# A change to a kernel

A Trainium2 kernel in raw Bass. Each change is traced through the code before it is run; then its result is given, and at the end why.

## The inputs

From the reference program:

~~~python
D_MODEL = 2048
BATCH = 1
SEQ = 128
DEPTH = 1
DEC_BATCH = 1
DEC_SEQ = 512
PAST_LEN = 128
GRID_W = 64
N_MOD = 6
EPS = 1e-6
GLA_HEADS = 4
GLA_DK = D_MODEL // 16
GLA_DV = D_MODEL // 8
GLA_KW = GLA_HEADS * GLA_DK
GLA_VW = GLA_HEADS * GLA_DV
GLA_RANK = 16
GLA_TAU = 16.0
GLA_CHUNK = 64
SWA_HEADS = 16
SWA_KV_HEADS = 4
SWA_GROUP = SWA_HEADS // SWA_KV_HEADS
SWA_HEAD_DIM = 64
SWA_QW = SWA_HEADS * SWA_HEAD_DIM
SWA_KVW = SWA_KV_HEADS * SWA_HEAD_DIM
WINDOW = 128
SWA_BLOCK = 128
ROPE_BASE = 10000.0
N_EXPERTS = 16
EXPERT_FF = D_MODEL // 2
CAPACITY_FACTOR = 2
IN_WIDTHS = (GLA_KW, GLA_KW, GLA_VW, GLA_VW, GLA_RANK, GLA_RANK, SWA_QW, SWA_KVW, SWA_KVW, D_MODEL, D_MODEL)
IN_DIM = 2 * GLA_KW + 2 * GLA_VW + 2 * GLA_RANK + SWA_QW + 2 * SWA_KVW + 2 * D_MODEL
kernel_name = 'hybrid_gla_swa_ec_diffusion_step'
~~~

The reference program's inputs, by name, type and shape:

~~~text
x_prompt: float32 [1, 128, 2048]
x_sample: float32 [1, 512, 2048]
state_gla_fwd: float32 [1, 1, 4, 128, 256]
state_gla_bwd: float32 [1, 1, 4, 128, 256]
cache_k: float32 [1, 1, 128, 4, 64]
cache_v: float32 [1, 1, 128, 4, 64]
c: float32 [1, 2048]
c_ctx: float32 [2048]
w_mod: float32 [1, 2048, 12288]
b_mod: float32 [1, 12288]
g_norm1: float32 [1, 2048]
w_in: float32 [1, 2048, 8736]
w_dec_f: float32 [1, 16, 512]
b_dec_f: float32 [1, 512]
w_dec_b: float32 [1, 16, 512]
b_dec_b: float32 [1, 512]
g_gla: float32 [1, 1024]
attn_sink: float32 [1, 16]
w_branch_a: float32 [1, 1024, 2048]
w_branch_b: float32 [1, 1024, 2048]
w_out: float32 [1, 2048, 2048]
g_norm2: float32 [1, 2048]
w_router: float32 [1, 2048, 16]
w_exp_gate: float32 [1, 16, 2048, 1024]
w_exp_up: float32 [1, 16, 2048, 1024]
w_exp_down: float32 [1, 16, 1024, 2048]
g_final: float32 [2048]
~~~

## The kernel

This version passes the check below. Parts that the changes do not touch are left out, as marked.

~~~python
from contextlib import ExitStack
import numpy as np
import concourse.bass as bass
from concourse import mybir
F32 = mybir.dt.float32
F32R = mybir.dt.float32r
I32 = mybir.dt.int32
U32 = mybir.dt.uint32
ALU = mybir.AluOpType
ACT = mybir.ActivationFunctionType
AX = mybir.AxisListType
ds = bass.ds
P = 128
D = 2048
KT = D // P
LAT, CTX = 512, 128
TOK = LAT + CTX
NT = TOK // P
EPS = 1e-6
BANK = 512
GH, GK, GV, RANK = 4, 128, 256, 16
# ... lines 22 to 27 left out
NE, FF = 16, 1024
FT = FF // P
CAP_L = 2 * LAT // NE
CAP_C = 2 * CTX // NE
CAP = CAP_L + CAP_C
COL_GV = 2 * GH * GK
COL_GR = COL_GV + GH * GV
COL_GA = COL_GR + GH * GV
COL_SQ = COL_GA + 2 * RANK
COL_SKV = COL_SQ + SH * HD
COL_GATE_A = COL_SKV + 2 * SKV * HD
COL_GATE_B = COL_GATE_A + D
GA_TILES = 3
SLOTS = 4
SLOT = 2048
# ... lines 43 to 60 left out
EXP_G = 3 * 8
X1_BANKS = (5, 6, 7, 2, 3, 4)
XW = D + 16
PLACE = (0, 3, 1, 4, 2)
ROWS = 3 * 16
ESLOTS = 8
TA, TB = 3 * P, TOK - 3 * P
# ... lines 68 to 71 left out
SP = 4
AHEAD = 3
P_A = 0
P_GATE = P_A + 9 * KT
P_OUT = P_GATE + 4 * 48
MOD_ROWS = [[r for r in range(48) if 3 + 24 * (r // 24) + r % 24 * 21 // 24 == k] for k in range(48)]
GATE_PIECES = ((0, KT), (KT, 8), (KT + 8, KT), (2 * KT + 8, 8))
P_EXP = P_OUT + 4 * KT
# ... lines 80 to 92 left out
    before = np.where(i[None, :] >= i[:, None], 0.0, -1e30)
    after = np.where(i[None, :] <= i[:, None], 0.0, -1e30)
# ... lines 95 to 108 left out
U_PLACE = [(5, 0, 3, 0), (6, 0, 4, 0), (5, 1, 3, 0), (6, 1, 4, 0), (5, 0, 7, 3), (6, 0, 8, 4), (5, 1, 7, 3),
           (6, 1, 8, 4), (5, 0, 9, 7)]
TILE_AT = ({4: 0, 0: 1, 1: 2, 2: 3, 3: 4}, {4: 0, 3: 1, 2: 2, 1: 3, 0: 4})
class Chain:
    def __init__(self, eng, sem):
        self.eng, self.sem, self.base, self.n = eng, sem, 0, 0
    def step(self, ins):
        ins.then_inc(self.sem, 1)
        self.n += 1
        self.eng.wait_ge(self.sem, self.base + self.n)
# ... lines 119 to 126 left out
def build(nc, T):
# ... lines 128 to 145 left out
    with ExitStack() as ctx:
        def sb(name, shape, dt=F32):
            return ctx.enter_context(nc.sbuf_tensor(name, shape, dt))
        def sem(name):
            return ctx.enter_context(nc.semaphore(name))
        ps = ctx.enter_context(nc.psum_tensor("ps", [P, 8, BANK], F32))
        cst = sb("cst", [P, C_END])
        ring = sb("ring", [P, SLOTS, SLOT])
        hT = sb("hT", [P, KT, TOK])
        ar_at = nc.sbuf_base
        ar = sb("ar", [P, 30288])
# ... lines 157 to 172 left out
        def area(at, *dims):
            n = int(np.prod(dims))
            v = ar[:, at:at + n]
            if len(dims) == 2:
                v = v.rearrange("p (a b) -> p a b", a=dims[0])
            if len(dims) == 3:
                v = v.rearrange("p (a b c) -> p a b c", a=dims[0], b=dims[1])
            return v
        def split_area(name, at, *dims):
            return nc.alloc_sbuf_tensor_at(name, [P, *dims], F32R, offset=ar_at + 4 * at)
        def hT_area(at, n):
            return hT[:, :, :].rearrange("p k t -> p (k t)")[:, at:at + n]
# ... lines 185 to 188 left out
        first_w = area(2560, 4, SLOT)
        second_w = [area(10752 + SLOT * q, SLOT) for q in range(3)] + [first_w[:, 0, :]]
# ... lines 191 to 218 left out
        Sbuf = [area(17920, GRP * BANK), area(17920 + GRP * BANK, GRP * BANK), area(14848, GRP * BANK)]
        pT = area(22016, 2, 4 * BANK)
        last_S = [area(27264 + BANK * i, BANK) for i in range(2)]
# ... lines 222 to 229 stand in the diff
        mrow = area(27216, NT, BANK)
        mtmp = [area(12800 + BANK * b, BANK) for b in range(5)]
        x1 = area(0, NT, D)
# ... lines 233 to 251 left out
        tkI = area(27616, 16)
        aff_sums = area(27632, NT, 16)
        flip = cst[0:CAP_L, C_FLIP:C_FLIP + CAP_L]
# ... lines 255 to 265 stand in the diff
        y_part = ring[0:CAP, 3, :]
        last_rows, last_prompt = area(XW, D), area(XW + 6912, D)
        tkP = area(27712, 1)
        s_cst = sem("consts_loaded")
# ... lines 270 to 276 stand in the diff
        s_condT, s_condS, s_cond0, s_bg, s_eps = (sem("cond_transposed"), sem("cond_silu"), sem("cond_cleared"),
                                                  sem("cond_bias_copied"), sem("eps_set_then_squares_by_dve"))
        s_mT_rd, first_high = sem("mod_rows_read"), sem("first_weights_high")
# ... lines 280 to 312 left out
        af_e, af_r, af_tr, af_cp, tk_d, tk_tr, tk_cp = (sem("aff_exp"), sem("aff_rows"), sem("aff_transposed"),
                                                        sem("aff_copied"), sem("topk"), sem("topk_transposed"), sem("topk_ready"))
        gi_cp, xs_ld, xs_tr = sem("gather_index"), sem("xs_then_last_rows_gathered"), sem("xs_transposed")
        hd_s, hd_r, hd_tr, hd_cp, ye_r, ye_st = (
# ... lines 317 to 324 left out
        def gate_split(sp, n, q, lo, hi):
            first = GATE_PIECES[q][0]
            def mod_sums(k):
                dve = sp.eng
                for r in MOD_ROWS[first + k]:
                    m, kk = r // 4, r % 4
                    part, row, g = m // 4, r % KT, G_GATE + mod_place(m)
                    v = ring[:, g % SLOTS, kk * BANK:(kk + 1) * BANK]
                    if kk == 0:
# ... lines 334 to 343 left out
                    if kk == 3:
                        dve.wait_ge(z_rd, n * 96 + (2 * GH + 32 * part + 2 * row + 3))
                        dve.sem_inc(slot_used, 1)
            sp.pieces(P_GATE + first, n * 48, lambda k: G_GATE + gate_place((first + k) // 4), n * 6,
                      (hT, oT, hT, swT)[q], lo, hi, mod_sums)
        def gate1_rows(dve, i, k):
            for at, place in enumerate(GATE1_AT):
# ... lines 351 to 364 left out
                if row % 4 == 3:
                    dve.wait_ge(m1_add, 2 * at + 3)
                    dve.sem_inc(slot_used, 1)
        def out_pieces(sp, eng, n, lo, hi):
            if lo == 0:
                eng.wait_ge(mT_ld, 16 * 3)
            sp.pieces(P_OUT, n * KT, G_OUT, n, hT, lo, min(hi, 12))
# ... lines 372 to 390 left out
        def copy_pT(act, u):
            for i, _ in enumerate(unit_keys(units[u][0])[1]):
# ... lines 393 to 396 left out
                act.activation(pT_of(u, i), ps[:, turned_bank(n), :], ACT.Copy).then_inc(pt_cp, 1)
        def copy_o(act, u):
            t, g = units[u]
            act.wait_ge(pv_pe, u + 1)
            act.activation(swT[:, 2 * g:2 * g + 2, t * P:(t + 1) * P],
                           ps[:, 6, 0:2 * P].rearrange("p (c q) -> p c q", c=2), ACT.Copy).then_inc(pv_cp, 1)
        def parts(*places):
            return [(k, ps[:, b, at * CAP:(at + n) * CAP].rearrange("p (k t) -> p k t", k=n)) for k, b, at, n in places]
        xs_parts = parts((0, 0, 0, 6), (6, 1, 0, 6), (12, 2, 0, 4))
        first_xs_parts = parts((0, 4, 0, 6), (6, 5, 0, 6), (12, 6, 0, 4))
        hid_parts = parts((0, 2, 0, 4), (4, 3, 0, 4))
        def bank_done(eng, done, before, b, last):
            if b < 4:
                eng.wait_ge(done, before * 4 + (b + 1))
            else:
                eng.wait_ge(piece_used, last + (SP + 1))
        class Split:
            def __init__(self, eng, high):
                self.eng, self.high = eng, high
            def pieces(self, first, turn, granule, gturn, src, lo, hi, beside=None):
                for k in range(lo, hi):
                    s, g = (first + k) % SP, granule(k) if callable(granule) else granule + k // 4
                    raw = ring[:, g % SLOTS, :].rearrange("p (k n) -> p k n", k=4)[:, k % 4, :]
                    if self.high:
# ... lines 421 to 435 stand in the diff
                s, raw = k % SP, first_w[:, k // 4, (k % 4) * BANK:(k % 4 + 1) * BANK]
                if self.high:
# ... lines 438 to 474 stand in the diff
        @block.sync
        def _(sync):
            def load(g, src, dst=None):
                first, turn = g
                s = first % SLOTS
                sync.wait_ge(slot_used, first + turn + 1)
                sync.sem_inc(loads_issued, 1)
                out = ring[:, s, :] if dst is None else dst(ring[:, s, :])
                sync.dma_start(out, src).then_inc(slot_ready[s], 16)
# ... lines 484 to 505 left out
            for at, (kind, i) in enumerate(CHUNK_ORDER):
                block, j = loaded[kind] // 4, loaded[kind] % 4
                loaded[kind] += 1
                col = (0, BANK, 2 * BANK, 3 * BANK, COL_GR, COL_GR + BANK, COL_SKV, COL_SQ, COL_SQ + BANK)[i]
                if kind == "W":
                    load((G_A + at, 0), w_in[:, 4 * j:4 * j + 4, col:col + BANK], k4)
                else:
                    load((G_A + at, 0), w_mod[:, 4 * j:4 * j + 4, 2 * D + block * BANK:2 * D + (block + 1) * BANK], k4)
            with sync.Fori(0, 4) as n:
                for j in range(12):
                    w, at = (w_a, w_b)[j // 6], j % 6
                    if at < 4:
                        src = w_in[:, 4 * at:4 * at + 4, ds(n * BANK + (COL_GATE_A, COL_GATE_B)[j // 6], BANK)]
                    else:
                        src = w[:, 4 * (at - 4):4 * (at - 4) + 4, ds(n * BANK, BANK)]
                    load((G_GATE + gate_place(j), n * 24), src, k4)
# ... lines 522 to 526 left out
            def expert(e, j):
                sync.wait_ge(piece_ready, e * EXP_G + (P_EXP + j + 1 - ESLOTS))
                sync.sem_inc(loads_issued, 1)
                at, out = ds(e, 1), exp_slot[j % ESLOTS]
                if j < 16:
                    src = (w_eg, w_eu)[j // 8][at, j % 8, :, :, :].squeeze(0)
                    sync.dma_start(k2(out), src).then_inc(exp_ready[j % ESLOTS], 16)
                else:
                    sync.dma_start(out, w_ed[at, :, j - 16, :].squeeze(0)).then_inc(exp_ready[j % ESLOTS], 16)
            sync.wait_ge(slot_used, SLOTS + G_OUT + 16)
            for j in range(2):
                expert(0, j)
            sync.wait_ge(piece_used, SP + P_EXP)
# ... lines 540 to 553 left out
        def _(pool):
            pool.dma_start(cst[:, 0:P], T["consts"][:, 0:P]).then_inc(rows_ld, 16)
            for at, src in ((0, T["c"][0]), (KT, T["c_ctx"]), (2 * KT, T["b_mod"][0, 0:2 * D]), (4 * KT, T["g_norm1"][0])):
                rows = src.rearrange("(k p) -> k p", p=P)
                pool.dma_start(cond[at:at + rows.shape[0], :], rows).then_inc(rows_ld, 16)
            def mod_load(dst, who, part, s, n=P):
                pool.dma_start(dst, row_bcast(mod_dram[who, part * D:(part + 1) * D], n)).then_inc(s, 16)
# ... lines 561 to 580 left out
            pool.wait_ge(piece_used, SP + 4 * KT)
            def load_state(s):
                h, dr = s // 2, s % 2
                src = T["state_gla_bwd" if dr else "state_gla_fwd"][0, 0, h]
                pool.dma_start(state_in[dr][h % 2], src).then_inc(st_ld[dr][h % 2], 16)
# ... lines 586 to 616 left out
            for n in range(4):
                if n:
# ... lines 619 to 622 left out
                    pool.sem_inc(mT_free, 1)
                mod_sum(n, 0)
                if n == 3:
                    pool.wait_ge(piece_ready, P_GATE + 3 * 48 + GATE_PIECES[3][0])
                    for i in range(3):
                        pool.dma_start(hT[:, 4 * i:4 * i + 4, :], mT_dram[:, 4 * i:4 * i + 4, :]).then_inc(mT_ld, 16)
# ... lines 629 to 690 left out
            def gather(col):
                pool.tensor_copy(gidx[:, :], col).then_inc(gi_cp, 1)
# ... lines 693 to 707 left out
            pool.wait_ge(slot_used, SLOTS + G_OUT + 16)
            pool.dma_start(gfin, row_bcast(T["g_final"])).then_inc(gf_ld, 16)
            def add_rows(e):
                pool.wait_ge(ye_r, e + 2)
                pool.sem_inc(loads_issued, 1)
# ... lines 713 to 715 left out
                pool.sem_inc(ye_free, 1)
            with pool.Fori(0, NE - 2) as e:
# ... lines 718 to 721 left out
                pool.sem_inc(loads_issued, 1)
# ... lines 723 to 740 left out
            for t in range(2, NT):
                pool.wait_ge(piece_ready, (NE - 1) * EXP_G + (P_EXP + 16 + t - 2 + 1))
# ... lines 743 to 758 left out
        def _(pe):
            def slot(first, turn):
                s = first % SLOTS
                pe.wait_ge(slot_ready[s], turn * 16 + 16 * (first // SLOTS + 1))
                return ring[:, s, :]
            pe.sem_inc(slot_used, SLOTS)
            pe.sem_inc(piece_used, SP)
# ... lines 766 to 778 left out
            def first_granules(section, upto):
                nonlocal n_first
                while n_first < 4 * section + upto:
# ... lines 782 to 793 left out
                    mm.then_inc(slot_used, 1)
# ... lines 795 to 816 left out
            def gate1_sum(i, bank, lo):
# ... lines 818 to 820 left out
                for q in range(4):
                    mm = pe.matmul(ps[32 * q:32 * q + 32, bank, lo:lo + 2 * P], gate1_ones,
                                   gate1_acc[i][:, q // 2, q % 2 * 2 * P:(q % 2 + 1) * 2 * P],
                                   start=True, stop=True, skip_group_check=True)
                mm.then_inc(s_mT, 1)
            def product(first, turn, n_k, bank_free, done, between=None, first_order=None, lo=0, hi=None):
                for k in range(lo, n_k if hi is None else hi):
                    s = (first + k) % SP
                    pe.wait_ge(piece_ready, turn + (first + k + 1))
# ... lines 830 to 838 stand in the diff
                    if between is not None:
                        between(k)
            def product_T(first, turn, bank_free, done, between=None):
                for k in range(KT):
                    s = (first + k) % SP
                    pe.wait_ge(piece_ready, turn + (first + k + 1))
# ... lines 845 to 862 stand in the diff
            def with_modulation(section, i):
                first_granules(section, 4 if section == SECTIONS else GRANULES_BY[i])
                if i == (1 if section == SECTIONS else 2):
# ... lines 866 to 871 left out
            product_T(P_A, 0, lambda b: pe.wait_ge(pj_ev, b + 1), pj_pe, lambda k: with_modulation(k // 4 + 1, k % 4))
            product_T(P_A + KT, 0, lambda b: pe.wait_ge(pj_ev, NT + b + 1), pj_pe, with_shift)
# ... lines 874 to 876 left out
            for k0 in range(0, KT, GA_TILES):
                for bank, lo, n in ((6, 0, LAT), (7, LAT, CTX)):
                    for k in range(k0, min(k0 + GA_TILES, KT)):
                        at = 2 * RANK * (k - k0)
                        mm = pe.matmul(ps[at:at + 2 * RANK, bank, 0:n], gaw[:, k, :], hT[:, k, lo:lo + n],
                                       start=(k0 == 0), stop=(k + GA_TILES >= KT))
            mm.then_inc(ga_pe, 1)
            def z_products(h):
# ... lines 885 to 889 left out
                for dr in range(2):
                    w = wdec[:, dr, h * GK:(h + 1) * GK]
                    pe.matmul(ps[:, 6 + dr, :], w, gaT[:, 0:LAT], start=True, stop=True)
                    mm = pe.matmul(ps[:, 5, dr * CTX:(dr + 1) * CTX], w, gaT[:, LAT:TOK],
                                   start=True, stop=True, skip_group_check=True)
                mm.then_inc(z_pe, 1)
            for i in (2, 3):
# ... lines 897 to 906 left out
                product(P_A + KT * i, 0, KT, bank_free, pj_pe, with_decays)
# ... lines 908 to 919 left out
            def intra_products(s, part):
# ... lines 921 to 923 left out
                for t in ((0, 1, 2, 3), (4,))[part]:
                    mm = pe.matmul(ps[:, 3, (t % 4) * P:(t % 4 + 1) * P], xk[:, t * P:(t + 1) * P],
                                   xq[:, t * P:(t + 1) * P], start=True, stop=True, skip_group_check=True)
# ... lines 927 to 929 left out
            def state_products(s, lo, hi):
                h, dr = s // 2, s % 2
                for u in range(lo, hi):
# ... lines 933 to 935 left out
                    bank, half, _, freed = U_PLACE[u]
# ... lines 937 to 942 left out
                    pe.matmul(ps[:, bank, half * GV:(half + 1) * GV],
                              ks2[dr][row:row + CH, at * P:(at + 1) * P], gv[row:row + CH, t, h * GV:(h + 1) * GV],
                              start=True, stop=True, skip_group_check=True).then_inc(u_pe, 1)
# ... lines 946 to 1066 left out
            for u, (t, g) in enumerate(units):
                _, blocks = unit_keys(t)
                first = first_block[u]
# ... lines 1070 to 1163 left out
            def x1_transposes(c, t):
                i = NT * c + t
                pe.wait_ge(x1_sc, i + 1)
                bank = X1_BANKS[i % 6]
                if i < 6:
                    if bank < NT:
                        pe.wait_ge(wo_rd, 4 * NT + bank + 1)
# ... lines 1171 to 1178 left out
            def logits(c):
# ... lines 1180 to 1183 left out
                for bank, lo, hi in ((1, LAT, TOK + 2), (0, 0, LAT)):
                    for g in range(4):
                        mm = pe.matmul(ps[32 * g:32 * g + 32, bank, 0:hi - lo], wrt[:, 4 * c + g, :], x1T[c][:, g, lo:hi],
                                       start=(c == 0), stop=(c == 3), skip_group_check=True)
                    if bank == 0 or c == 3:
# ... lines 1189 to 1232 left out
            def xs_transposes(lo, hi, done, bank=0):
                v = xs[0:CAP, 0:D].rearrange("r (g p k) -> r g k p", g=8, k=2)
                for k in range(lo, hi):
                    mm = pe.transpose(ps[:, bank + k // 6, (k % 6) * CAP:(k % 6 + 1) * CAP], v[:, k // 2, k % 2, :],
                                      ident[0:CAP, 0:CAP])
                mm.then_inc(done, 1)
            def hid_transposes(half):
                for k in range(4):
                    col = (4 * half + k) * P
                    mm = pe.transpose(ps[:, 2 + half, k * CAP:(k + 1) * CAP], hid[0:CAP, col:col + P], ident[0:CAP, 0:CAP])
                mm.then_inc(hd_tr, 1)
            pe.wait_ge(af_cp, 1)
            for i, (lo, hi, done) in enumerate(((0, 6, tk_tr), (6, 12, xs_first), (12, KT, xs_tr))):
                pe.wait_ge(n2_h, i + 1)
                xs_transposes(lo, hi, done, 4)
            def expert_pe(e, last):
                def gate_up(j, n, kks):
# ... lines 1250 to 1260 stand in the diff
                    pe.wait_ge(piece_ready, e * EXP_G + (P_EXP + j + 1))
                    if j < 15:
                        gate_up(j, (0, 1), (0, 1)).then_inc(piece_used, 1)
                    else:
                        gate_up(j, (0,), (0, 1)).then_inc(up_half, 1)
                        gate_up(j, (1,), (0, 1)).then_inc(piece_used, 1)
# ... lines 1267 to 1271 left out
                    xs_transposes(0, 12, xs_first)
                pe.wait_ge(hd_r, 2 * e + 2)
                hid_transposes(1)
# ... lines 1275 to 1296 stand in the diff
            with pe.Fori(0, NE - 1) as e:
                expert_pe(e, False)
            expert_pe(NE - 1, True)
        @block.scalar
        def _(act):
            ch = Chain(act, act_step)
            def x_copies(t):
                for q in range(4):
                    act.wait_ge(h_tr, 4 * t + q + 1)
                    act.activation(hT[:, 4 * q:4 * q + 4, t * P:(t + 1) * P],
                                   ps[:, q, :].rearrange("p (k t) -> p k t", k=4), ACT.Copy).then_inc(h_cp, 1)
# ... lines 1308 to 1315 left out
            def mod_rows(section):
                act.wait_ge(slot_used, SLOTS + 4 * section + 4)
                act.activation(modrow[:, 0, :], ps[:, 7, :], ACT.Copy).then_inc(mr_a, 1)
# ... lines 1319 to 1333 left out
            def gate1_copy(i, bank, lo):
# ... lines 1335 to 1337 left out
                act.activation(modc[:, 0:2 * P], ps[:, bank, lo:lo + 2 * P], ACT.Copy).then_inc(mc_ev, 1)
            def mod_sum(n, part):
                act.wait_ge(s_mT, n * 3 + (13 + part))
                act.wait_ge(mc_st, n * 96 + (128 + 32 * part))
                act.activation(modc[:, 0:2 * P], ps[:, 7, 0:2 * P], ACT.Copy).then_inc(mc_ev, 1)
# ... lines 1343 to 1349 left out
            for i, dst in enumerate((gqT, gkT)):
                if i:
# ... lines 1352 to 1356 left out
                    act.activation(modrow[:, 0, :], ps[:, 7, :], ACT.Copy).then_inc(mr_a, 1)
# ... lines 1358 to 1362 left out
                for b in range(4):
                    bank_done(act, pj_pe, i, b, P_A + KT * i + KT - 1)
                    act.activation(dst[:, b, 0:TA], ps[:, b, 0:TA], ACT.Copy).then_inc(pj_ev, 1)
                bank_done(act, pj_pe, i, 4, P_A + KT * i + KT - 1)
# ... lines 1367 to 1371 left out
            act.activation(gaT[0:n, 0:LAT], ps[0:n, 6, :], ACT.Copy).then_inc(ga_ev, 1)
            act.activation(gaT[0:n, LAT:TOK], ps[0:n, 7, 0:CTX], ACT.Copy).then_inc(ga_ev, 1)
# ... lines 1374 to 1398 left out
            def key_copies(s, part):
# ... lines 1400 to 1403 left out
                act.activation(ks2[s % 2][:, lo:lo + n], ps[:, 4, 0:n], ACT.Copy).then_inc(kt_cp, 1)
# ... lines 1405 to 1409 left out
            for i in range(2):
# ... lines 1411 to 1418 left out
                else:
                    act.wait_ge(piece_used, SP + P_A + KT * 4 - 2)
                    gla_exps(0)
                for b in range(NT):
                    bank_done(act, pj_pe, 2 + i, b, P_A + KT * (2 + i) + KT - 1)
                    act.activation(gv[:, b, i * BANK:(i + 1) * BANK], ps[:, b, :], ACT.Copy).then_inc(pj_ev, 1)
# ... lines 1425 to 1444 left out
            for c in range(3):
                for k in range(AHEAD, KT):
# ... lines 1447 to 1450 left out
                    if c and 0 <= b < NT:
                        act.wait_ge(gr_tr, (c - 1) * NT + b + 1)
                        act.activation(oT[:, 4 * (c - 1):4 * c, b * P:(b + 1) * P],
                                       ps[:, 5 + b % 2, :].rearrange("p (k t) -> p k t", k=4), ACT.Copy).then_inc(gr_cp, 1)
# ... lines 1455 to 1462 left out
            for b in range(NT):
# ... lines 1464 to 1466 left out
                act.activation(kd[:, :, 0, :], kp, ACT.Copy).then_inc(k_dup, 1)
                act.activation(kd[:, :, 1, :], kp, ACT.Copy).then_inc(k_dup, 1)
                if b == NT - 1:
                    act.activation(krow_out, ps[:, b, 0:SKV * HD], ACT.Copy).then_inc(k_dup, 1)
                act.activation(svr[:, b, :], ps[:, b, SKV * HD:2 * SKV * HD], ACT.Copy).then_inc(pj_ev, 1)
            for k in range(AHEAD, KT):
# ... lines 1473 to 1475 left out
                if k >= 6 and k % 3 == 0:
                    g = (k - 6) // 3
                    act.wait_ge(k_tr, g + 1)
                    act.activation(skT[:, g, 0:LAT], ps[:, 6, :], ACT.Copy).then_inc(k_cp, 1)
                    act.activation(skT[:, g, LAT:TOK + P], ps[:, 7, 0:2 * P], ACT.Copy).then_inc(k_cp, 1)
            for i in range(2):
# ... lines 1482 to 1487 left out
                for b in range(4):
                    bank_done(act, pj_pe, 7 + i, b, P_A + KT * (7 + i) + KT - 1)
                    act.activation(swT[:, 4 * i + b, 0:TA], ps[:, b, 0:TA], ACT.Copy).then_inc(pj_ev, 1)
                bank_done(act, pj_pe, 7 + i, 4, P_A + KT * (7 + i) + KT - 1)
                act.activation(swT[:, 4 * i:4 * i + 4, TA:TOK], ps[:, 4:6, :].rearrange("p b (c t) -> p (b c) t", c=2),
                               ACT.Copy).then_inc(pj_ev, 1)
# ... lines 1494 to 1518 left out
            def merged_copy(n, b):
                act.wait_ge(mt_pe, n * NT + (b + 1))
                act.activation(mTc[:, :, b * P:(b + 1) * P],
                               ps[:, 5 + b % 3, :].rearrange("p (k t) -> p k t", k=4), ACT.Copy).then_inc(mt_cp, 1)
            def gates_act(n, first, last):
# ... lines 1524 to 1529 left out
                for q in (0, 2):
# ... lines 1531 to 1534 left out
                    if q == 0 and not first:
# ... lines 1536 to 1578 left out
            for c in range(4):
                to = x1T[c][:, :, TOK:TOK + 2] if c < 3 else kept
                a = act.activation(to, shifts[:, 4 * c:4 * c + 4, :], ACT.Copy)
            ch.step(a)
            act.sem_inc(n2_cp, 1)
            def copy_x1T(c):
                for t in range(NT):
                    i = NT * c + t
                    act.wait_ge(n2_tr, i + 2)
                    act.activation(x1T[c][:, :, t * P:(t + 1) * P],
                                   ps[:, X1_BANKS[i % 6], :].rearrange("p (k t) -> p k t", k=4), ACT.Copy).then_inc(n2_cp, 1)
# ... lines 1590 to 1593 left out
            act.activation(x1T[3][:, :, TOK:TOK + 2], kept[:, :, :], ACT.Copy)
# ... lines 1595 to 1598 left out
            act.activation(lgT[:, LAT:TOK + 2], ps[:, 1, 0:CTX + 2], ACT.Copy).then_inc(lg_cp, 1)
            act.wait_ge(lg_pe, 5)
            act.activation(lgT[:, 0:LAT], ps[:, 0, :], ACT.Copy).then_inc(lg_cp, 1)
            act.wait_ge(af_e, 1)
            act.activation(aff[:, 0, 0:NT], aff[:, 0, 0:NT], ACT.Exp).then_inc(af_e, 1)
            act.wait_ge(x1_st, 16 * 4)
# ... lines 1605 to 1627 stand in the diff
                    act.wait_ge(ye_r, NE)
                    junk = ps[:, 4:8, :]
                else:
                    act.wait_ge(hd_cp, 2 * NE)
# ... lines 1632 to 1635 left out
            def expert_act(e, last):
                split_expert(e, AHEAD, 13)
                act.wait_ge(piece_used, e * EXP_G + (SP + P_EXP + 8))
# ... lines 1639 to 1660 left out
                split_expert(e, 20, EXP_G)
# ... lines 1662 to 1665 left out
            for n in range(4):
                act.wait_ge(hd_r, 2 * NE + n + 1)
                act.activation(ps[0:CAP, n, :], ye[0:CAP, n * BANK:(n + 1) * BANK], ACT.Square,
                               accum_out=part[0:CAP, n, 0:1]).then_inc(hd_h, 1)
            act.wait_ge(hd_cp, 2 * NE + 1)
            act.activation(part[0:CAP, 1, 1:2], part[0:CAP, 0, 1:2], ACT.Sqrt, scale=1.0 / D,
                           bias=epsb[0:CAP, :]).then_inc(hd_h, 1)
        @block.vector
        def _(dve):
# ... lines 1675 to 1679 left out
            dve.sem_inc(pj_ev, NT)
            dve.sem_inc(gt_dve, NT)
            dve.sem_inc(wo_rd, NT)
            dve.sem_inc(gr_cp, 2)
            dve.sem_inc(mt_cp, 1)
            dve.sem_inc(mT_free, 1)
            dve.sem_inc(ye_free, 1)
            dve.sem_inc(ye_r, 1)
# ... lines 1688 to 1711 left out
            def shift(section):
                dve.wait_ge(slot_used, SLOTS + 4 * (SECTIONS + section) + 4)
# ... lines 1714 to 1741 left out
            for section in range(SECTIONS):
# ... lines 1743 to 1750 left out
                if section == 2:
                    dve.wait_ge(piece_ready, P_A + KT + 12)
# ... lines 1753 to 1819 left out
            def state_chain(s, lo, hi):
# ... lines 1821 to 1824 left out
                for u in range(lo, hi):
                    c = order[u]
                    bank, half, made, _ = U_PLACE[u]
# ... lines 1828 to 1837 left out
                    src, dst = (8, 9) if u == 1 else (u - 2, u - 1)
# ... lines 1839 to 1842 left out
            def out_copies(h):
                for i, b in enumerate((2, 1, 0)):
# ... lines 1845 to 1847 left out
                    src = ps[:, b, 0:n * GV].rearrange("p (t v) -> p t v", t=n)
# ... lines 1849 to 1915 left out
            def softmax_front(u):
# ... lines 1917 to 1928 left out
                dve.tensor_tensor(sf[:, 3, :], sf[:, 0, :], sink[:, GRP * g:GRP * g + GRP], ALU.subtract).then_inc(sc_mx, 1)
# ... lines 1930 to 2034 left out
            dve.tensor_tensor(a0, a0, a1[:, :, 0:1].to_broadcast([P, NT, NE]), ALU.subtract).then_inc(af_e, 1)
# ... lines 2036 to 2040 left out
            dve.tensor_copy(affT[0:ROWS, 0:2 * P], ps[0:ROWS, 5, 0:2 * P]).then_inc(af_cp, 1)
            dve.wait_ge(af_cp, 1)
# ... lines 2043 to 2058 left out
            first, turned = tkT[0:CAP_L, :, 0:NE], ps[0:CAP_L, 6, 0:2 * NE].rearrange("p (v c) -> p v c", v=2)
            ch.step(dve.tensor_tensor(tkD[0:CAP_L], first, turned, ALU.subtract))
# ... lines 2061 to 2067 left out
            dve.tensor_copy(idxT[CAP_L:CAP, 0:NE], tkT[CAP_L:CAP, 1, 2 * NE:]).then_inc(tk_cp, 1)
            ch.step(dve.tensor_scalar(tkP[0:CAP_C, :], ps[0:CAP_C, 7, 2 * ROWS + ROWS - 1:3 * ROWS], -float(LAT), None, ALU.add))
            dve.memset(idxT[:, NE:NE + 1], 0).then_inc(tk_cp, 1)
            dve.wait_ge(tk_cp, 2)
# ... lines 2072 to 2097 stand in the diff
            dve.wait_ge(br_ld, 64)
            dve.wait_ge(ga_is, 1)
            low_expert(0, 0, 2)
            dve.wait_ge(xs_ld, 16)
            norm_xs(0, 768)
# ... lines 2103 to 2112 stand in the diff
                r = stat[:, NT + t:NT + t + 1]
                ch.step(dve.reciprocal(r, r))
                dve.scalar_tensor_tensor(yrow[t], yrow[t], r, gfin, ALU.mult, ALU.mult).then_inc(y_r, 1)
            def last_expert_dve(e):
# ... lines 2117 to 2120 left out
                dve.wait_ge(up_half, e + 1)
                hid_product(0)
                dve.wait_ge(piece_used, e * EXP_G + (SP + P_EXP + 16))
# ... lines 2124 to 2133 left out
                low_expert(e, 23, EXP_G)
# ... lines 2135 to 2141 left out
                for n in range(4):
                    cols = slice(n * BANK, (n + 1) * BANK)
                    dve.wait_ge(up_half, NE + n + 1)
# ... lines 2145 to 2154 left out
                dve.wait_ge(hd_h, 2 * NE + 4)
                dve.tensor_reduce(part[0:CAP, 0, 1:2], part[0:CAP, :, 0:1].rearrange("p c t -> p t c"), AX.X, ALU.add)\
                   .then_inc(hd_cp, 1)
                dve.wait_ge(hd_h, 2 * NE + 5)
# ... lines 2159 to 2163 left out
            def expert_dve(e):
# ... lines 2165 to 2169 left out
                dve.wait_ge(up_half, e + 1)
                hid_product(0)
                dve.wait_ge(piece_used, e * EXP_G + (SP + P_EXP + 16))
                hid_product(1)
                low_hid(e, 0)
# ... lines 2175 to 2184 stand in the diff
                dve.wait_ge(g2_ld, 32)
                dve.wait_ge(ye_free, e + 1)
                dve.scalar_tensor_tensor(ye[0:CAP, :], ps[0:CAP, 4:8, :].rearrange("p b n -> p (b n)"),
# ... lines 2188 to 2196 left out
def kernel(**inputs):
# ... lines 2198 to 2202 left out
    T = {name: nc.dram_tensor(name, a.shape, F32, kind="ExternalInput").ap() for name, a in arrays.items()}
    for name, shape in OUTS:
        T[name] = nc.dram_tensor(name, shape, F32, kind="ExternalOutput").ap()
# ... lines 2206 to 2208 left out
~~~

## The check

Each version is built for the chip and then run in the instruction-level simulator with its race detector on. The run must end, and the outputs must be finite and agree with the reference within bounds. A version can fail by a data race, a semaphore race, a deadlock, NaN or inf, wrong values, a read of memory that it has not written, or a refusal by the build. The simulator fills memory that was never written with NaN and refuses most reads of bytes that still belong to an earlier tile.

## Change 1, to the kernel above

~~~diff
--- before.py
+++ after.py
@@ -222,8 +222,8 @@
         last_pT = [area(26112 + BANK * i, BANK) for i in range(2)]
         rp = area(27264, 2, BANK)
         krow_out = area(28544, SKV * HD)
-        spW = split_area("split_weights", 18000, SP, 2, BANK)
-        spX = split_area("split_tokens", 18000 + SP * 2 * BANK, SP, 2, TOK)
+        spW = area(18000, SP, BANK)
+        spX = area(18000 + SP * 2 * BANK, SP, TOK)
         mTc = area(10240, 4, TOK)
         mT_last = {12 + k: mTc[:, k, :] for k in range(4)}
         sg = area(15424, NT, BANK)
@@ -255,11 +255,11 @@
         vals, idxf = area(26496, CAP), area(26576, CAP)
         idxu = area(26656, CAP).bitcast(U32)
         xs = area(0, XW)
-        xsT = split_area("split_xsT", XW, 2, KT, CAP)
-        hidT = split_area("split_hidT", XW + 2560, 2, FT, CAP)
+        xsT = area(XW, KT, CAP)
+        hidT = area(XW + 2560, FT, CAP)
         hid = area(XW + 3840, FF)
         ye = area(XW + 4864, D)
-        spE = split_area("split_experts", XW + 6912, SP, 2, SLOT)
+        spE = area(XW + 6912, SP, SLOT)
         exp_slot = [ring[:, 0, :], ring[:, 1, :]] + [hT_area(i * SLOT, SLOT) for i in range(5)] + [area(XW + 6912 + SP * 2 * SLOT, SLOT)]
         gfin = ring[:, 2, :]
         yrow = [area(0, D), arows, exp_slot[0], exp_slot[1], exp_slot[2]]
@@ -270,7 +270,7 @@
         slot_ready = [sem(f"slot_ready{s}") for s in range(SLOTS)]
         slot_used = sem("slots_used")
         exp_ready = [sem(f"expert_slot_ready{s}") for s in range(ESLOTS)]
-        piece_high, piece_ready, piece_used = sem("pieces_high"), sem("pieces_ready"), sem("pieces_used")
+        piece_ready, piece_used = sem("pieces_ready"), sem("pieces_used")
         xs_first, up_half = sem("xs_first_transposed"), sem("up_half_product_then_last_banks")
         mT_st, mT_free, mT_ld, xs_h, xs_l, hd_h = (sem("merged_stored"), sem("merged_free"), sem("merged_loaded"),
                                                    sem("xs_high"), sem("xs_low"), sem("hidden_high_then_last_rows_squared"))
@@ -421,15 +421,12 @@
                         if k % 4 == 0:
                             self.eng.wait_ge(slot_ready[g % SLOTS], gturn * 16 + 16 * (g // SLOTS + 1))
                         self.eng.wait_ge(piece_used, turn + (first + k + 1))
-                        self.eng.activation(spW[:, s, 0, :], raw, ACT.Copy)
-                        self.eng.activation(spX[:, s, 0, :], (src[k] if type(src) is dict else src[:, k, :]), ACT.Copy).then_inc(piece_high, 1)
-                    else:
-                        self.eng.wait_ge(piece_high, turn + (first + k + 1))
-                        a = self.eng.tensor_tensor(spW[:, s, 1, :], raw, spW[:, s, 0, :].bitcast(F32), ALU.subtract)
+                        a = self.eng.activation(spW[:, s, :], raw, ACT.Copy)
                         if k % 4 == 3:
                             a.then_inc(slot_used, 1)
-                        self.eng.tensor_tensor(spX[:, s, 1, :], (src[k] if type(src) is dict else src[:, k, :]), spX[:, s, 0, :].bitcast(F32),
-                                               ALU.subtract).then_inc(piece_ready, 1)
+                        self.eng.activation(spX[:, s, :], (src[k] if type(src) is dict else src[:, k, :]), ACT.Copy).then_inc(piece_ready, 1)
+                    else:
+                        self.eng.wait_ge(piece_ready, turn + (first + k + 1))
                         if beside:
                             beside(k)
             def first_weights(self, k):
@@ -438,37 +435,31 @@
                     if k % 4 == 0:
                         self.eng.wait_ge(x_ld[k // 4], 32)
                     self.eng.wait_ge(piece_used, P_A + k + 1)
-                    self.eng.activation(spW[:, s, 0, :], raw, ACT.Copy).then_inc(first_high, 1)
+                    self.eng.activation(spW[:, s, :], raw, ACT.Copy).then_inc(first_high, 1)
                 else:
                     self.eng.wait_ge(first_high, k + 1)
-                    self.eng.tensor_tensor(spW[:, s, 1, :], raw, spW[:, s, 0, :].bitcast(F32), ALU.subtract)
             def first_tokens(self, k):
                 s = k % SP
                 if self.high:
-                    self.eng.activation(spX[:, s, 0, :], hT[:, k, :], ACT.Copy).then_inc(piece_high, 1)
+                    self.eng.activation(spX[:, s, :], hT[:, k, :], ACT.Copy).then_inc(piece_ready, 1)
                 else:
-                    self.eng.wait_ge(piece_high, P_A + k + 1)
-                    self.eng.tensor_tensor(spX[:, s, 1, :], hT[:, k, :], spX[:, s, 0, :].bitcast(F32), ALU.subtract)\
-                        .then_inc(piece_ready, 1)
+                    self.eng.wait_ge(piece_ready, P_A + k + 1)
             def second_weights(self, k):
                 s, raw = k % SP, second_w[k // 4][:, (k % 4) * BANK:(k % 4 + 1) * BANK]
                 if self.high:
                     if k % 4 == 0:
                         self.eng.wait_ge(x_ld[k // 4], 48)
                     self.eng.wait_ge(piece_used, P_A + KT + k + 1)
-                    self.eng.activation(spW[:, s, 0, :], raw, ACT.Copy).then_inc(first_high, 1)
+                    self.eng.activation(spW[:, s, :], raw, ACT.Copy).then_inc(first_high, 1)
                 else:
                     self.eng.wait_ge(first_high, KT + k + 1)
-                    self.eng.tensor_tensor(spW[:, s, 1, :], raw, spW[:, s, 0, :].bitcast(F32), ALU.subtract)
             def second_tokens(self, k):
                 s = k % SP
                 if self.high:
                     self.eng.wait_ge(h_m, KT + k + 1)
-                    self.eng.activation(spX[:, s, 0, :], hT[:, k, :], ACT.Copy).then_inc(piece_high, 1)
+                    self.eng.activation(spX[:, s, :], hT[:, k, :], ACT.Copy).then_inc(piece_ready, 1)
                 else:
-                    self.eng.wait_ge(piece_high, P_A + KT + k + 1)
-                    self.eng.tensor_tensor(spX[:, s, 1, :], hT[:, k, :], spX[:, s, 0, :].bitcast(F32), ALU.subtract)\
-                        .then_inc(piece_ready, 1)
+                    self.eng.wait_ge(piece_ready, P_A + KT + k + 1)
             def chunk(self, i, lo=0, hi=KT):
                 self.pieces(P_A + KT * i, 0, lambda k: chunk_granule(i, k // 4), 0, hT, lo, hi, lambda k: gate1_rows(self.eng, i, k))
         block = ctx.enter_context(nc.Block())
@@ -830,9 +821,7 @@
                     for b in first_order if k == 0 and first_order else range(NT):
                         if k == 0:
                             bank_free(b)
-                        for x, w in ((0, 0), (0, 1), (1, 0)):
-                            mm = pe.matmul(ps[:, b, :], spX[:, s, x, b * P:(b + 1) * P], spW[:, s, w, :],
-                                           start=(k == 0 and x == w), stop=(k == n_k - 1 and x == 1))
+                        mm = pe.matmul(ps[:, b, :], spX[:, s, b * P:(b + 1) * P], spW[:, s, :], start=(k == 0), stop=(k == n_k - 1))
                         if k == n_k - 1 and b < 4:
                             mm.then_inc(done, 1)
                     mm.then_inc(piece_used, 1)
@@ -845,18 +834,14 @@
                     for c in range(4):
                         if k == 0:
                             bank_free(c)
-                        for x, w in ((0, 0), (1, 0), (0, 1)):
-                            mm = pe.matmul(ps[:, c, 0:TA], spW[:, s, w, c * P:(c + 1) * P], spX[:, s, x, 0:TA],
-                                           start=(k == 0 and x == w), stop=(k == KT - 1 and w == 1))
+                        mm = pe.matmul(ps[:, c, 0:TA], spW[:, s, c * P:(c + 1) * P], spX[:, s, 0:TA],
+                                       start=(k == 0), stop=(k == KT - 1))
                         if k == KT - 1:
                             mm.then_inc(done, 1)
                         if k == 0 and c == 0:
                             bank_free(4)
-                        for x, w in ((0, 0), (1, 0), (0, 1)):
-                            mm = pe.matmul(ps[:, 4 + c // 2, (c % 2) * TB:(c % 2 + 1) * TB],
-                                           spW[:, s, w, c * P:(c + 1) * P],
-                                           spX[:, s, x, TA:TOK], start=(k == 0 and c % 2 == 0 and x == w),
-                                           stop=(k == KT - 1 and w == 1), skip_group_check=True)
+                        mm = pe.matmul(ps[:, 4 + c // 2, (c % 2) * TB:(c % 2 + 1) * TB], spW[:, s, c * P:(c + 1) * P],
+                                       spX[:, s, TA:TOK], start=(k == 0 and c % 2 == 0), stop=(k == KT - 1), skip_group_check=True)
                     mm.then_inc(piece_used, 1)
                     if between is not None:
                         between(k)
@@ -1250,11 +1235,10 @@
                     bank, k0, s = 2 * (j // 8), 2 * (j % 8), j % SP
                     for kk in kks:
                         k = k0 + kk
-                        for x, w in ((0, 0), (0, 1), (1, 0)):
-                            for i in n:
-                                col = kk * FF + i * BANK
-                                mm = pe.matmul(ps[0:CAP, bank + i, :], xsT[:, x, k, :], spE[:, s, w, col:col + BANK],
-                                               start=(k == 0 and x == w), stop=(k == KT - 1 and x == 1))
+                        for i in n:
+                            col = kk * FF + i * BANK
+                            mm = pe.matmul(ps[0:CAP, bank + i, :], xsT[:, k, :], spE[:, s, col:col + BANK],
+                                           start=(k == 0), stop=(k == KT - 1))
                     return mm
                 pe.wait_ge(xs_l, e + 1)
                 for j in range(16):
@@ -1275,22 +1259,19 @@
                 pe.wait_ge(ye_r, e + 1)
                 if last:
                     pe.wait_ge(y_sq, 2)
-                def down(k, n, x, w):
-                    return pe.matmul(ps[0:CAP, 4 + n, :], hidT[:, x, k, :], spE[:, (16 + k) % SP, w, n * BANK:(n + 1) * BANK],
-                                     start=(k == 0 and x == w), stop=(k == FT - 1 and x == 1))
+                def down(k, n):
+                    return pe.matmul(ps[0:CAP, 4 + n, :], hidT[:, k, :], spE[:, (16 + k) % SP, n * BANK:(n + 1) * BANK],
+                                     start=(k == 0), stop=(k == FT - 1))
                 for k in range(FT):
                     pe.wait_ge(piece_ready, e * EXP_G + (P_EXP + 16 + k + 1))
                     if k % 4 == 0:
                         pe.wait_ge(hd_cp, 2 * e + (k // 4 + 1))
                     if last and k == FT - 1:
                         for n in range(4):
-                            for x, w in ((0, 0), (0, 1), (1, 0)):
-                                mm = down(k, n, x, w)
-                            mm.then_inc(up_half, 1)
+                            down(k, n).then_inc(up_half, 1)
                     else:
-                        for x, w in ((0, 0), (0, 1), (1, 0)):
-                            for n in range(4):
-                                mm = down(k, n, x, w)
+                        for n in range(4):
+                            mm = down(k, n)
                         mm.then_inc(piece_used, 1)
                     if k == 0 and not last:
                         xs_transposes(12, KT, xs_tr)
@@ -1605,23 +1586,23 @@
             act.wait_ge(n2_st, 16 * 6)
             def copy_xs(lo, hi):
                 for dst, src in xs_parts[lo:hi]:
-                    a = act.activation(xsT[:, 0, dst:dst + src.shape[1], :], src, ACT.Copy)
+                    a = act.activation(xsT[:, dst:dst + src.shape[1], :], src, ACT.Copy)
                 a.then_inc(xs_h, 1)
             def copy_hid(e, half):
                 act.wait_ge(hd_tr, 2 * e + (half + 1))
                 dst, src = hid_parts[half]
-                act.activation(hidT[:, 0, dst:dst + 4, :], src, ACT.Copy).then_inc(hd_h, 1)
+                act.activation(hidT[:, dst:dst + 4, :], src, ACT.Copy).then_inc(hd_h, 1)
             def split_expert(e, lo, hi):
                 for j in range(lo, hi):
                     s = j % SP
                     act.wait_ge(exp_ready[j % ESLOTS], e * (16 * EXP_G // ESLOTS) + 16 * (j // ESLOTS + 1))
                     act.wait_ge(piece_used, e * EXP_G + (P_EXP + j + 1))
-                    act.activation(spE[:, s, 0, :], exp_slot[j % ESLOTS], ACT.Copy).then_inc(piece_high, 1)
+                    act.activation(spE[:, s, :], exp_slot[j % ESLOTS], ACT.Copy).then_inc(piece_ready, 1)
             split_expert(0, 0, AHEAD)
             for i, done in enumerate((tk_tr, xs_first, xs_tr)):
                 act.wait_ge(done, 1 if i else 5)
                 dst, src = first_xs_parts[i]
-                act.activation(xsT[:, 0, dst:dst + src.shape[1], :], src, ACT.Copy).then_inc(xs_h if i else af_cp, 1)
+                act.activation(xsT[:, dst:dst + src.shape[1], :], src, ACT.Copy).then_inc(xs_h if i else af_cp, 1)
             def y_square(t):
                 act.wait_ge(y_ld[t], 16 * GH // 2 + 16 if t < 4 else 16)
                 if t < 2:
@@ -2072,26 +2053,15 @@
             dve.tensor_copy(idxT[0:CAP_C, NE:NE + 1], tkP[0:CAP_C, :]).then_inc(tk_cp, 1)
             dve.tensor_tensor(gateT[0:CAP_L, :], first[:, 0, :], turned[:, 0, :], ALU.max)
             dve.tensor_copy(gateT[CAP_L:CAP, :], tkT[CAP_L:CAP, 0, 2 * NE:]).then_inc(tk_cp, 1)
-            def low_xs(some_parts):
-                for dst, src in some_parts:
-                    n = src.shape[1]
-                    a = dve.tensor_tensor(xsT[:, 1, dst:dst + n, :], src, xsT[:, 0, dst:dst + n, :].bitcast(F32),
-                                          ALU.subtract)
-                return a
             def hid_product(half):
                 cols = slice(half * BANK, (half + 1) * BANK)
                 dve.tensor_tensor(hid[0:CAP, cols], hid[0:CAP, cols], ps[0:CAP, 2 + half, :], ALU.mult).then_inc(hd_r, 1)
             def low_hid(e, half):
                 dve.wait_ge(hd_h, 2 * e + (half + 1))
-                dst, src = hid_parts[half]
-                dve.tensor_tensor(hidT[:, 1, dst:dst + 4, :], src, hidT[:, 0, dst:dst + 4, :].bitcast(F32),
-                                  ALU.subtract).then_inc(hd_cp, 1)
+                dve.sem_inc(hd_cp, 1)
             def low_expert(e, lo, hi):
                 for j in range(lo, hi):
-                    s = j % SP
-                    dve.wait_ge(piece_high, e * EXP_G + (P_EXP + j + 1))
-                    dve.tensor_tensor(spE[:, s, 1, :], exp_slot[j % ESLOTS], spE[:, s, 0, :].bitcast(F32), ALU.subtract)\
-                       .then_inc(piece_ready, 1)
+                    dve.wait_ge(piece_ready, e * EXP_G + (P_EXP + j + 1))
             def norm_xs(lo, hi):
                 v = xs[0:CAP, lo:hi]
                 dve.scalar_tensor_tensor(v, v, xs[0:CAP, D:D + 1], arows[0:CAP, lo:hi], ALU.mult, ALU.add).then_inc(n2_h, 1)
@@ -2103,10 +2073,9 @@
             norm_xs(768, 1536)
             norm_xs(1536, D)
             dve.wait_ge(af_cp, 2)
-            low_xs(first_xs_parts[:1]).then_inc(xs_l, 1)
+            dve.sem_inc(xs_l, 1)
             low_expert(0, 2, AHEAD)
             dve.wait_ge(xs_h, 2)
-            low_xs(first_xs_parts[1:])
             def y_scale(t):
                 dve.wait_ge(gf_ld, 16)
                 dve.wait_ge(y_sq, t + 1)
@@ -2175,10 +2144,9 @@
                 low_expert(e, 18, 19)
                 low_hid(e, 1)
                 dve.wait_ge(xs_h, 2 * e + 3)
-                low_xs(xs_parts[:2])
                 low_expert(e, 19, 20)
                 dve.wait_ge(xs_h, 2 * e + 4)
-                low_xs(xs_parts[2:]).then_inc(xs_l, 1)
+                dve.sem_inc(xs_l, 1)
                 low_expert(e, 20, EXP_G)
                 low_expert(e + 1, 0, AHEAD)
                 dve.wait_ge(piece_used, e * EXP_G + (SP + P_EXP + EXP_G))
~~~

### Trace

1. The hunks in order.
- `spW`, `spX`: split float32r tensors become plain F32 areas with no high/low dimension.
- `xsT`, `hidT`, `spE`: the same change.
- `piece_high` is removed.
- `Split.pieces`: ScalarE alone copies weights and tokens. It now increments `slot_used` and `piece_ready`, while the VectorE half only waits on `piece_ready` and runs `beside(k)`.
- `first_*`, `second_*`: the subtractions go, and `piece_ready` comes from ScalarE.
- `product`, `product_T`, `gate_up`, `down`: three matmuls become one, with new start/stop flags.
- `copy_xs`, `copy_hid`, `split_expert`: new indexing, with `piece_ready` from ScalarE.
- `low_xs` is removed. `low_hid` becomes `sem_inc(hd_cp)`, `low_expert` becomes waits, and `xs_l` becomes `sem_inc`.

2. Space and indices. Old `spW` and `spX` spanned words 18000 to 18000+4096+5120=27216. The new `spW` ends at 20048 and `spX` at 20048+2560=22608, inside the old span. `xsT` is 16*80=1280 words at 2064, ending at 3344. `hidT` is 640 words at 4624. `spE` is 8192 words at 8976, ending at 17168. All lie inside their old ranges, and the last `exp_slot` keeps its offset. Nothing grows.

3. Operands and precision. Both matmul operands are now F32, of one dtype, in SBUF, and each output stays within one bank. Does dropping the low parts lose precision? They corrected a float32r rounding, and the copies are now F32 to F32, so no remainder is left to carry. The Trainium skill's TensorE page lists fp32 as a weight dtype that merely lacks fast weight load. No wrong value is visible here.

4. Accumulation flags. In `product`, k=0 has `start=(k == 0)` and k = n_k - 1 has stop. In `product_T`, banks 4 and 5 hold two 256-column groups each. At k=0, c=0 starts bank 4, and c=1 has start False and finds its bits clear, so it overwrites. For c=2 and c=3 bank 5 behaves the same way. At k=1 every write adds. The PSUM page ("PSUM — Partial Sum Buffer") allows this idiom for disjoint columns. In `gate_up`, j=0 kk=0 starts banks 0 and 1, j=8 starts banks 2 and 3, and j=15 splits by `n` with k=15 stopping each. `down` starts at k=0 and stops at k=7. Closed.

5. Could TensorE read `xsT` parts before they are written, as `xs_l` rises after only the first part? `xs_l` reaches 1 after `dve.wait_ge(af_cp, 2)`, when k=0..5 are copied. TensorE's j=0..2 read k=0..5. j=3 reads k=6,7 and waits for `piece_ready` of piece 3. ScalarE issues the three `first_xs_parts` copies after `split_expert(0, 0, AHEAD)`, whose range is 0..2. Piece 3 comes from `split_expert(e, AHEAD, 13)`, behind those copies on the same engine, which the skill describes as strict FIFO. The earlier weights copy without an increment relied on the same order. Closed by `split_expert(e, AHEAD, 13)`.

6. Later experts. `copy_xs` raises `xs_h`. VectorE waits for 2e+3 and 2e+4 and then runs `dve.sem_inc(xs_l, 1)`. A sequencer increment says nothing of earlier VectorE instructions that VectorE has not waited for or drained, but the data it covers was written by ScalarE, whose completion the wait saw. At e=0 the waits are 3 and 4, after the two initial increments, and `xs_l` reaches 2 for TensorE's wait at e=1. `hd_cp` follows `hd_h` in the same manner: 1 and 2 at e=0, 31 and 32 at e=15. VectorE's reads of banks 2 and 3 in `hid_product` are signalled by `hd_r` before TensorE transposes into them. Closed.

7. Expert slots. `sync.wait_ge(piece_ready, e * EXP_G + (P_EXP + j + 1 - ESLOTS))` guards the reload. The only visible reader is now ScalarE's copy, which carries that increment. For j=8, e=0 the wait is P_EXP+1, met by piece 0. Closed.

8. Ring slots. The sync queue waits `sync.wait_ge(slot_used, first + turn + 1)`, and `slot_used` begins at `SLOTS`=4. Granule g therefore goes into slot g%4 when g-3 releases have been counted. That is read as "granules 0..g-4 are all released". It holds only if releases come in granule order. Who releases in the gate phase?
- Weights granules: now ScalarE, `a.then_inc(slot_used, 1)` at k%4==3.
- Modulation granules: VectorE, `dve.wait_ge(z_rd, ...)` and `dve.sem_inc(slot_used, 1)` in `mod_sums` at kk==3.
Before the change both releases were issued by VectorE in program order, in one loop. Now two engines add to one counter.

9. Does something else order them? ScalarE's piece k waits for `slot_ready` and for `piece_used >= turn + (first + k + 1)`. `piece_used` comes from TensorE after its matmuls, and TensorE waits for `piece_ready`, which ScalarE now produces. VectorE has left that cycle: it waits for `piece_ready` and then runs `beside(k)`. Trips by hand: at k=0..3 ScalarE copies pieces 0..3 and releases one weights granule at k=3. At k=4..7 it needs only TensorE's `piece_used` and the next granule's load, and releases again at k=7. Meanwhile VectorE may still be in `mod_sums(3)`, held by `z_rd`. The printed parts of `product` hold TensorE back by bank only at k=0, so the middle of a product has no such hold. The left-out lines of the callbacks cannot be examined.

10. A concrete overlap. Take relative granules with modulation granule m still in use by VectorE and weights granule m+1 loaded. With 0..m-1 released, the counter is 4+m. ScalarE finishes m+1 and the counter is 4+m+1. The load of granule m+4 waits for exactly m+5 and passes. It writes slot m%4, which is where VectorE reads `v = ring[:, g % SLOTS, ...]`. The value m+5 was meant to show VectorE's release of m, and was met by ScalarE's release of m+1. A wait can thus be met by different increments, and an overwrite of live ring bytes follows.

11. The same holds in the chunk phase. `CHUNK_ORDER` mixes kind "W" with `w_mod` loads in the same ring. `chunk` passes `gate1_rows(self.eng, i, k)` as `beside`, and that function releases its granule by `dve.wait_ge(m1_add, 2 * at + 3)` and `dve.sem_inc(slot_used, 1)`. The body of `CHUNK_ORDER` is left out, but both kinds are loaded in the printed loop. So the fault can arise in the chunk phase too.

12. Remaining waits on `piece_ready`. `dve.wait_ge(piece_ready, P_A + KT + 12)` is now met by ScalarE, whose pieces do not need VectorE's removed subtractions. The pool queue's wait before loading `hT` is met after ScalarE's reads of `hT`. No cycle of waits appears in the printed lines, so a deadlock is not the finding.

13. Weighing. Arithmetic, space, flags and the expert phase close. The fault is `slot_used`: two engines increment it with no order between them, while the sync queue's thresholds assume granule order. The unordered increments exist on any schedule; the overwrite of a slot still being read is a possible consequence of them. The semaphore race comes first, at a ring load's wait in the chunk phase, ahead of the data race on `ring`. The forecast is a semaphore race on `slot_used`.

Verdict before the run: it fails with a semaphore race (chance of passing: 6 in 100).

### Result

The version failed with a data race.

~~~text
RaceCondition: Single-core race (core 0)
WRITE(ar) without proper synchronization with prior op READ(ar) which is PE instruction #716, but this WRITE is only synchronized with PE instructions through #715.
Prior Instruction I-2033 :  PE Matmult wait:S[pieces_ready]>=63 out=[dt.float32@ps_set:[[4096, 128], [1, 512]]] in=[dt.float32@ar_set+19024:[[30288, 128], [1, 512]], dt.float32@ar_set+23376:[[30288, 128], [1, 128]]] start_tensor_calc=False stop_tensor_calc=False tile_size=(128, 128) tile_position=(0, 0) 
Current Instruction I-6060 : ACT Activation out=[dt.float32@ar_set+22784:[[30288, 128], [1, 640]]] in=[dt.float32@ar_set+10240:[[30288, 128], [1, 640]], 0, -0.0625, 0] func=ActivationFunctionType.Exp 
~~~

## Trying a fix

The message says that the ACT `Exp` writes words 22784 to 23423 of `ar` while PE matmul #716, waiting for 63 pieces, may still read its tokens at 23376. Piece 62 uses s=2, and the new `spX` puts it at 22096 + 2*640 = 23376. `act.wait_ge(piece_used, SP + P_A + KT * 4 - 2)` leaves pieces 62 and 63 open before `gla_exps(0)`. The old stride, 2*640, kept them from 24656 upwards; the compact `spX` line broke that. A repair must keep slot addresses that the reuse counts assume. The old strides do so for unprinted users too, unlike one longer wait; `spW` and `spE` have the same slip. Separately, steps 8 to 11 found the split `slot_used` releases; VectorE must order them again.

~~~diff
--- before.py
+++ after.py
@@ -223,6 +223,6 @@
         rp = area(27264, 2, BANK)
         krow_out = area(28544, SKV * HD)
-        spW = area(18000, SP, BANK)
-        spX = area(18000 + SP * 2 * BANK, SP, TOK)
+        spW = area(18000, SP, 2, BANK)[:, :, 0, :]
+        spX = area(18000 + SP * 2 * BANK, SP, 2, TOK)[:, :, 0, :]
         mTc = area(10240, 4, TOK)
         mT_last = {12 + k: mTc[:, k, :] for k in range(4)}
@@ -260,5 +260,5 @@
         hid = area(XW + 3840, FF)
         ye = area(XW + 4864, D)
-        spE = area(XW + 6912, SP, SLOT)
+        spE = area(XW + 6912, SP, 2, SLOT)[:, :, 0, :]
         exp_slot = [ring[:, 0, :], ring[:, 1, :]] + [hT_area(i * SLOT, SLOT) for i in range(5)] + [area(XW + 6912 + SP * 2 * SLOT, SLOT)]
         gfin = ring[:, 2, :]
@@ -422,10 +422,10 @@
                             self.eng.wait_ge(slot_ready[g % SLOTS], gturn * 16 + 16 * (g // SLOTS + 1))
                         self.eng.wait_ge(piece_used, turn + (first + k + 1))
-                        a = self.eng.activation(spW[:, s, :], raw, ACT.Copy)
-                        if k % 4 == 3:
-                            a.then_inc(slot_used, 1)
+                        self.eng.activation(spW[:, s, :], raw, ACT.Copy)
                         self.eng.activation(spX[:, s, :], (src[k] if type(src) is dict else src[:, k, :]), ACT.Copy).then_inc(piece_ready, 1)
                     else:
                         self.eng.wait_ge(piece_ready, turn + (first + k + 1))
+                        if k % 4 == 3:
+                            self.eng.sem_inc(slot_used, 1)
                         if beside:
                             beside(k)
~~~

Every remaining copy and matmul uses the address that its high part had before the change, so the `Exp` again misses slots 2 and 3, and no space total grows. VectorE releases each weights granule after `piece_ready`, which follows both ScalarE copies, and, as in the passing kernel, before `beside(k)`. The risk is an unprinted wait that leaned on VectorE's removed subtractions, or a fault later than the first report. The printed waits make a pass likely. Chance of passing: 80 in 100.

The patched version passed the check.

The run confirms the patch as a whole, without a chip run; neither the `spE` line nor the `slot_used` hunk was tested alone. The patch cures the overlap; it gives up the compact slots and ScalarE's release of the weights granules. "A repair must keep slot addresses" is too strict: a longer wait before `gla_exps(0)` might also remove the reported overlap, which no run tried. "`spW` and `spE` have the same slip" holds for their strides; no message showed harm there. "Unprinted users too" is a guess at left-out lines.

## Why change 1 failed

The deciding rule comes from the code: `piece_used` starts at 4, so the threshold of 66 proves pieces 0 to 61 consumed and frees only slots 0 and 1. Before the change the Exp's write met only those two slots. A chip could be harmed too: the Trainium skill's architecture overview calls unsynced concurrent access by independent engines a real hazard. Corruption there was not run.

The trace in hindsight. Step 2 went wrong. It puts the end of the new `spX` at "20048+2560=22608", but the printed start is `18000 + SP * 2 * BANK`, so the range is 22096 to 24656. It also assumed that staying inside the old span suffices, without asking which slot now holds each address. The constant in the wait before `gla_exps(0)` was printed, and no step tested it against the new stride. The exact address of the Exp came only with the message. The body of `gla_exps` is left out, so that this Exp belongs to `gla_exps(0)` is inferred from the printed wait, which ends at piece 61, and from the message, in which piece 62 is not covered.

Steps 8 to 11 found that ScalarE and VectorE both release into `slot_used`. The concern is sound as a counter argument on the printed lines, but no run shows that race, and the left-out lines of the callbacks may order the two engines. The patched version does not have it in `pieces`: the release moved back to VectorE with `self.eng.sem_inc(slot_used, 1)`, after the wait on `piece_ready`. Step 13 ranked it first, and the message names `ar` instead. Step 13 also counts space among the closed points, which repeats the error of step 2.

To carry over. When a buffer's slot stride shrinks inside unchanged scratch space, recompute every slot's address range and compare it with waits that release only some slots before the overlapping area is reused.
